# A change to a kernel

A Trainium2 kernel in Tile for eight cores. Each change is traced through the code before it is run; then its result is given, and at the end why.

## The inputs

From the reference program:

~~~python
D_MODEL = 2048
BATCH = 1
SEQ = 512
DEPTH = 2
GRID_W = 64
CTX_LEN = 256
D_MLSTM = D_MODEL // 2
N_MLSTM_HEADS = 4
MLSTM_HEAD_DIM = D_MLSTM // N_MLSTM_HEADS
MLSTM_CHUNK = 64
QK_CONV = 3
N_DIR = 2
D_POOL = D_MODEL - D_MLSTM
POOL_WINDOWS = (2, 4, 8, 16)
N_POOL_GROUPS = len(POOL_WINDOWS)
POOL_GROUP_DIM = D_POOL // N_POOL_GROUPS
N_GATE = 2 * N_DIR * N_MLSTM_HEADS
N_IN_EVEN = 5 * D_MLSTM + N_GATE + 2 * D_POOL
EVEN_SPLITS = (D_MLSTM, 2 * D_MLSTM, 3 * D_MLSTM, 4 * D_MLSTM, 5 * D_MLSTM,
               5 * D_MLSTM + N_GATE, 5 * D_MLSTM + N_GATE + D_POOL)
D_SGU = D_MODEL
N_SGU_HEADS = 8
SGU_HEAD_DIM = D_SGU // N_SGU_HEADS
SGU_CHUNK = 128
N_IN_ODD = 3 * D_SGU
N_EVEN = (DEPTH + 1) // 2
N_ODD = DEPTH // 2
DEEPNORM_ALPHA = (2.0 * DEPTH) ** 0.25
DEEPNORM_BETA = (8.0 * DEPTH) ** -0.25
LN_EPS = 1e-5
kernel_name = "hybrid_mlstm_pool_sgu_deepnorm_prefix"
_drawn_inputs = setup_float32
def setup_float32(seed: int = 0) -> dict:
    key = jax.random.key(0)
    ks = jax.random.split(key, 24)
    def nrm(k, shape, s):
        return jax.random.normal(k, shape, jnp.float32) * s
    d = D_MODEL
    fgate_base = jnp.linspace(3.0, 6.0, N_MLSTM_HEADS, dtype=jnp.float32)
    return {
        "x": nrm(ks[0], (BATCH, SEQ, d), 1.0),
        "c": nrm(ks[1], (BATCH, d), 1.0),
        "ctx": nrm(ks[2], (BATCH, CTX_LEN, d), 1.0),
        "c_ctx": nrm(ks[3], (d,), 1.0),
        "ada_w": nrm(ks[4], (DEPTH, d, 3 * d), 0.5 * d ** -0.5),
        "ada_b": nrm(ks[5], (DEPTH, 3 * d), 0.02),
        "post_ln_g": 1.0 + nrm(ks[6], (DEPTH, d), 0.05),
        "post_ln_b": nrm(ks[7], (DEPTH, d), 0.02),
        "w_in_even": nrm(ks[8], (N_EVEN, d, N_IN_EVEN), d ** -0.5),
        "conv_qk": nrm(ks[9], (N_EVEN, QK_CONV, 2 * D_MLSTM), QK_CONV ** -0.5),
        "b_igate": nrm(ks[10], (N_EVEN, N_DIR, N_MLSTM_HEADS), 0.1),
        "b_fgate": fgate_base + nrm(ks[11], (N_EVEN, N_DIR, N_MLSTM_HEADS), 0.1),
        "mh_norm_g": 1.0 + nrm(ks[12], (N_EVEN, D_MLSTM), 0.05),
        "pool_w": nrm(ks[13], (N_EVEN, N_POOL_GROUPS, POOL_GROUP_DIM, POOL_GROUP_DIM), POOL_GROUP_DIM ** -0.5),
        "pool_scale": 1.0 + nrm(ks[14], (N_EVEN, D_POOL), 0.1),
        "w_out_even": nrm(ks[15], (N_EVEN, D_MLSTM + D_POOL, d), DEEPNORM_BETA * (D_MLSTM + D_POOL) ** -0.5),
        "w_in_odd": nrm(ks[16], (N_ODD, d, N_IN_ODD), d ** -0.5),
        "sgu_ln_g": 1.0 + nrm(ks[17], (N_ODD, D_SGU), 0.05),
        "sgu_ln_b": nrm(ks[18], (N_ODD, D_SGU), 0.02),
        "w_sp": nrm(ks[19], (N_ODD, N_SGU_HEADS, SGU_CHUNK, SGU_CHUNK), SGU_CHUNK ** -0.5),
        "b_sp": 1.0 + nrm(ks[20], (N_ODD, N_SGU_HEADS, SGU_CHUNK), 0.1),
        "w_out_odd": nrm(ks[21], (N_ODD, D_SGU, d), DEEPNORM_BETA * D_SGU ** -0.5),
    }
def setup_float32(seed=0):
    import zlib
    import numpy as np
    out = dict(_drawn_inputs(seed))
    spreads = {}
    factors = {'ctx': 8.0,
     'c_ctx': 5.511,
     'ada_b': 5.491,
     'conv_qk': 127.835,
     'b_igate': 200.0,
     'b_fgate': 3.694,
     'mh_norm_g': 8.0,
     'pool_scale': 8.0,
     'sgu_ln_g': 8.0,
     'sgu_ln_b': 47.264,
     'b_sp': 7.679}
    for name, (base, spread) in spreads.items():
        noise = np.random.default_rng([zlib.crc32(name.encode()), seed]).standard_normal(out[name].shape)
        drawn = base * np.exp(spread * noise) if base else spread * noise
        out[name] = __import__('jax').numpy.asarray(drawn.astype(out[name].dtype))
    for name, factor in factors.items():
        out[name] = (out[name] * factor).astype(out[name].dtype)
    return out
def setup_inputs():
    return {k: jnp.asarray(v).astype(jnp.bfloat16) for k, v in setup_float32(0).items()}
~~~

## The kernel

This version passes the check below. Parts that the changes do not touch are left out, as marked.

~~~python
import math
import numpy as np
from concourse import bass, mybir
from concourse.kernels.custom_comms.operand import DstId, remote_transfer
from concourse.libnrt import (
    TRN2_NUM_CORES_PER_NODE as NODE,
    PhysicalAddress,
    get_dma_mask_from_physical,
    logical_to_physical_core_id,
)
BF = mybir.dt.bfloat16
F32 = mybir.dt.float32
# ... lines 13 to 15 left out
ALPHA = (2.0 * 2) ** 0.25
EPS = 1e-5
# ... lines 18 to 30 left out
def kernel(tc, ins, outs):
    nc = tc.nc
    P = 128
# ... lines 34 to 40 stand in the diff
    win_d = ins["w_in_even"][0].rearrange("(k p) n -> p k n", p=P)
    wod_d = ins["w_in_odd"][0].rearrange("(k p) n -> p k n", p=P)
    wout0_d = ins["w_out_even"][0].rearrange("(k p) n -> p k n", p=P)
    wout1_d = ins["w_out_odd"][0].rearrange("(k p) n -> p k n", p=P)
    sbp = tc.sbuf_pool(name="sb", bufs=1)
    psp = tc.psum_pool(name="ps", bufs=8)
    with sbp as sb, psp as ps, tc.manual_schedule(engines={mybir.EngineType.PE}):
        def T(shape, dt, name, **kw):
            return sb.tile(shape, dt, name=name, **kw)
        def bank(name, shape=None, dt=F32):
            return ps.tile(shape or [P, 512], dt, name=name, tag="b")
        xl = [T([P, 8, 512], BF, f"xl{j}") for j in range(2)]
        xc = T([P, 8, 2, 256], BF, "xc")
        qk_o = T([P, 1280], BF, "qk_o")
        r_o = T([P, 512], BF, "r_o")
        hs_o = T([P, 8], F32, "hs_o")
        yp_all = T([P, 8, 512], BF, "yp_all")
# ... lines 58 to 74 stand in the diff
        xs = T([P, 6, 256], BF, "xs")
        nc.scalar.dma_start(
            out=xs[:, 2:6, :], in_=x_d.rearrange("(a p) n -> p a n", p=P)[:, :, bass.ds(apid * 256, 256)]
        )
        nc.scalar.dma_start(
            out=xs[:, 0:2, :], in_=ctx_d.rearrange("(a p) n -> p a n", p=P)[:, :, bass.ds(apid * 256, 256)]
        )
        ada0 = T([P, 16, 2, 256], BF, "ada0", tag="W0")
        ada_v = ada_d.rearrange("l (k p) (s n) -> l p k s n", p=P, s=3)
# ... lines 84 to 89 left out
        adab_r = T([1, 2, 3, 256], BF, "adab_r")
# ... lines 91 to 96 left out
        bg_r = T([1, 2, 2, 4], BF, "bg_r")
# ... lines 98 to 100 left out
        wk, wq = wkq[:, 0, :, :], wkq[:, 1, :, :]
        wvug = T([P, 16, 260], BF, "wvug", tag="W3")
        woz = T([P, 16, 256], BF, "woz", tag="W4")
        wzp = T([P, 16, 128], BF, "wzp")
        wg = T([P, 16, 16], BF, "wg")
        ptab = T([P, P], F32, "ptab")
# ... lines 107 to 109 left out
        def load(out, in_, gate=None):
            if gate is not None:
                eng, d, s_ = gate
                if eng is nc.scalar:
                    eng.copy(d, s_)
                else:
                    eng.tensor_copy(d, s_)
            nc.sync.dma_start(out=out, in_=in_)
        def win(c0, n=128):
            return win_d[:, :, bass.ds(pid * 128 + c0, n)]
        load(wg[:], win_d[:, :, 5120:5136])
        load(wk, win(1024))
        idb = T([P, P], BF, "idb")
        idrev = T([P, 2 * P], F32, "idrev")
        ident, rev = idrev[:, :P], idrev[:, P:]
        nc.vector.memset(idb[:], 0.0)
        nc.vector.memset(idrev[:], 0.0)
        for t_, cm, base in ((idb[:], -1, 0), (ident, -1, 0), (rev, 1, -(P - 1))):
# ... lines 128 to 133 stand in the diff
        nc.gpsimd.memset(ones_p[:], 1.0)
        ones_f = T([P, P], F32, "ones_f")
# ... lines 136 to 154 left out
        vaug = T([P, 6, 130], BF, "vaug")
        nc.gpsimd.memset(vaug[:, :, 128:130], 2.0)
        lnln = T([P, 1], F32, "lnln")
# ... lines 158 to 160 left out
        sil = T([P, 16, 2], BF, "sil")
        nc.scalar.activation(sil[:].rearrange("p k s -> p s k"), cT_ps[:].rearrange("p (s k) -> p s k", s=2), ACT.Silu)
        cols = T([P, 16], F32, "cols")
        xT = T([P, 2, 768], BF, "xT", tag="xT")
        for j in range(2):
            tp = bank(f"xt{j}", [P, 768], BF)
# ... lines 167 to 170 left out
        for s in range(2):
            for j in range(2):
                pt = ps4[2 * s + j]
# ... lines 174 to 217 left out
        for i, nm in enumerate(("sgu_ln_g", "sgu_ln_b", "post_ln_g", "post_ln_b")):
# ... lines 219 to 222 left out
        with tc.collective(
            replica_groups=GROUPS, shared_outs=[t[:] for t in shared], sems=len(RECV)
        ) as cc:
            sem_of = dict(zip(RECV, cc.sems))
            def gather(name, dst, src, pattern):
                s = sem_of[name]
                inc = cc.remote_dma_broadcast_einops(dst, src, remote_sem=s, repeat=pattern)
                cc.wait_inc(s, inc, acquire=[dst])
            def to_partner(name, dst, src):
                s = sem_of[name]
                n = 0
                for arm in tc.SwitchCoreId([mybir.EngineType.Pool], n=4 * NODE):
                    me = arm.logical % 8
                    peer = arm.logical - me + (me ^ 1)
                    phys = logical_to_physical_core_id(peer, arm.node_id_4, trn_type="TRN2")
                    pa = PhysicalAddress.from_phys(phys)
                    mask = get_dma_mask_from_physical(arm.pa.phys, phys)
                    n = bin(mask).count("1")
                    assert n == 16
                    cc.remote_dma_fused([
                        remote_transfer(
                            dst_ids=[DstId(rid=pa.rid, pnc=pa.pnc)], dma_engine_mask=mask,
                            remote_sem=s.sem, src=src, dst=dst,
                        )
                    ])
                cc.wait_inc(s, n, acquire=[dst])
            gather("xl0", xl[0][:], xm_l[0][:], "R p f -> S p R f")
            gather("xl1", xl[1][:], xm_l[1][:], "R p f -> S p R f")
            gather("xc", xc[:], xm_c[:], "R p j f -> S p R j f")
            def kmm(out, lhsT_f, rhs_f, first=True, last=True, js=(0, 1)):
                ks = [(r, j) for j in js for r in range(8)]
                for i, (r, j) in enumerate(ks):
                    nc.tensor.matmul(
# ... lines 256 to 264 stand in the diff
                nc.scalar.activation(c1[:], src[:, 0:n], ACT.Copy, scale=cols[:, t0 + 1 : t0 + 2])
                nc.vector.scalar_tensor_tensor(
                    c1[:, 1:n], src[:, 0 : n - 1], cols[:, t0 : t0 + 1], c1[:, 1:n], mult, add
                )
                nc.vector.scalar_tensor_tensor(
# ... lines 270 to 297 stand in the diff
                nc.vector.tensor_copy(g2t[:, 0, p0 : p0 + 2, :], pt[:, :, c0 : c0 + 4 : 2])
                for b in range(2):
                    nc.vector.tensor_copy(g2t[:, 1, p1 + b, :], pt[:, 1 - b, c0 + 1 : c0 + 4 : 2])
            u_sb = T([P, 4, 128], BF, "u_sb")
            for a in range(2):
                pt = bank(f"ug{a}", [P, 2, 132])
# ... lines 304 to 308 left out
                put_gates(pt, 0, 2 + 2 * a, 4 - 2 * a)
                nc.scalar.copy(u_sb[:, 2 * a : 2 * a + 2, :], pt[:, :, 4:132])
            vc_ps = bank("vc_ps", [P, 2, 132])
            for b in range(2):
                kmm(vc_ps[:, b, :], lambda r, j: xc[:, r, j, b * 128 : b * 128 + 128],
                    lambda r, j: wvug[:, 2 * r + j, 0:132], last=False)
                nc.tensor.matmul(vc_ps[:, b, :], lhsT=ones_r[:], rhs=bg[:, 0:132], start=False, stop=True)
            put_gates(vc_ps, 128, 0, 0)
# ... lines 317 to 323 stand in the diff
                nc.vector.tensor_tensor_scan(
                    ex[:, d, 1:6], ones_f[:, 0:5], spl[:, d, 0:5], 0.0, mult, add
                )
            v_ps = bank("v_ps")
            def v_block(t):
                kmm(v_ps[:, t * 128 : t * 128 + 128], lambda r, j: xl[j][:, r, t * 128 : t * 128 + 128],
                    lambda r, j: wvug[:, 2 * r + j, 0:128])
# ... lines 331 to 337 stand in the diff
                                 start=True, stop=True)
            r_s = T([P, 512], BF, "r_s")
            nc.scalar.copy(r_s[:], rt_ps[:])
            to_partner("r", r_o[:], r_s[:])
            v_block(2)
            nf_ps = bank("nf_ps", [P, 2, 6])
# ... lines 344 to 385 left out
            mc_ps = bank("mc_ps", [P, 2, 12])
            for d in range(2):
                nc.tensor.matmul(mc_ps[:, d, :], lhsT=(m12 if d == 0 else m12r)[:], rhs=ident[0:12, 0:12], start=True, stop=True)
# ... lines 389 to 396 stand in the diff
            for s in range(6):
                for d in range(2):
# ... lines 399 to 415 left out
                    pf[d][s] = w
            g3 = vaug[0:1, 2, 0:1]
            adag0 = T([P, 16, 256], BF, "adag0", tag="W5")
# ... lines 419 to 424 stand in the diff
            nc.vector.scalar_tensor_tensor(gzp[:], tzp[:], 1.0, zp_ps[:], add, mult)
            c2_ps = bank("c2_ps", [P, 10], BF)
            nc.tensor.transpose(c2_ps[:], rows2[:], idb[0:10, 0:10])
            nc.vector.tensor_copy(cols[:, 6:16], c2_ps[:])
            hcols = T([P, 2], F32, "hcols")
            nc.vector.tensor_scalar(hcols[:], cols[:, 6:8], 0.5, None, mult)
            yp_ps = bank("yp_ps")
            nc.tensor.matmul(yp_ps[:], lhsT=pw[:, 0, :], rhs=r_s[:], start=True, stop=False)
            nc.tensor.matmul(yp_ps[:], lhsT=pw[:, 1, :], rhs=r_o[:], start=False, stop=True)
# ... lines 434 to 439 stand in the diff
                pt = bank(f"oz{t}", [P, 256])
                kmm(pt[:], lambda r, j: xl[j][:, r, t * 128 : t * 128 + 128], lambda r, j: woz[:, 2 * r + j, :])
                nc.scalar.activation(th_o[:, t, :], pt[:, 0:128], ACT.Tanh, scale=0.5)
                tz = T([P, 128], BF, "tz", tag="tz", bufs=2)
                nc.scalar.activation(tz[:], pt[:, 128:256], ACT.Tanh, scale=0.5)
                nc.vector.scalar_tensor_tensor(gz[:, t, :], tz[:], 1.0, pt[:, 128:256], add, mult)
            def s_block(s):
                sp = bank(f"s{s}")
                nc.tensor.matmul(sp[:], lhsT=qk[:, 512 + s * 128 : 640 + s * 128], rhs=qk[:, 0:512], start=True, stop=False)
                nc.tensor.matmul(sp[:], lhsT=qk_o[:, 512 + s * 128 : 640 + s * 128], rhs=qk_o[:, 0:512], start=False, stop=True)
                for d in range(2):
                    lo, hi = rng[d, s]
                    nc.vector.tensor_tensor(pf[d][s][:, lo:hi], sp[:, lo:hi], pf[d][s][:, lo:hi], mult)
# ... lines 453 to 457 left out
            s_block(3)
            oz_block(2)
# ... lines 460 to 526 stand in the diff
                    nc.tensor.matmul(cps[:, j : j + 1], lhsT=adab_r[:, l, 2, j * 128 : j * 128 + 128], rhs=ones_r[:, 0:1],
                                     start=True, stop=False)
                    for k in range(16):
# ... lines 530 to 536 stand in the diff
                                     rhs=ident, start=True, stop=True)
                g = T([P, 256], F32, f"gate_s{nm}")
# ... lines 539 to 589 stand in the diff
                    nc.tensor.matmul(op[t][:], lhsT=yp_all[:, r, t * 128 : t * 128 + 128], rhs=wout0[:, 8 + r, :],
                                     start=r == 0, stop=False)
            op_p(0)
# ... lines 593 to 716 stand in the diff
~~~

## The check

Each version is built for the chip and then run in the instruction-level simulator with its race detector on. The run must end, and the outputs must be finite and agree with the reference within bounds. A version can fail by a data race, a semaphore race, a deadlock, NaN or inf, wrong values, a read of memory that it has not written, or a refusal by the build. The simulator fills memory that was never written with NaN and refuses most reads of bytes that still belong to an earlier tile. Tile gives a tile its slot at its first write; tiles of one tag take their slots in the order in which the code first writes them, while other ready work may be reordered; a deadlock over slots is found when the kernel is built.

## Change 1, to the kernel above

~~~diff
--- before.py
+++ after.py
@@ -34,7 +34,6 @@
     mult, add, sub = ALU.mult, ALU.add, ALU.subtract
     pid = nc.sync.partition_id()
     apid = nc.scalar.partition_id()
-    vpid = nc.vector.partition_id()
     pooltab_d = nc.inline_tensor(_pool_tables(), name="pooltab")
     x_d, ctx_d = ins["x"][0], ins["ctx"][0]
     ada_d = ins["ada_w"]
@@ -58,17 +57,19 @@
         ym_b = T([P, 2, 8, 256], BF, "ym_b")
         s0_all = [T([P, 8, 4], F32, f"s0_all{h}") for h in range(2)]
         sv_all = [T([P, 8, 4], F32, f"sv_all{h}") for h in range(2)]
-        s1_all = [T([P, 8, 4], F32, f"s1_all{h}") for h in range(2)]
+        s1_all = [T([P, 8, 2], F32, f"s1_all{t}") for t in range(4)]
         shared = [*xl, xc, qk_o, r_o, hs_o, yp_all, ym_b, *s0_all, *sv_all, *s1_all]
         ym_all = [ym_b[:, h, :, :] for h in range(2)]
-        x1_all = [t[:].rearrange("p r (j f) -> p r j f", j=2) for t in xl]
-        y1_all = [
-            yp_all[:].rearrange("p r (j f) -> p r j f", j=2),
-            ym_b[:].rearrange("p h r f -> p (h r f)").rearrange("p (r j f) -> p r j f", r=8, j=2),
+        def by_tile(ap):
+            return ap.rearrange("p (b r j f) -> p b r j f", b=2, r=8, j=2)
+        x1_all = [by_tile(t[:].rearrange("p r f -> p (r f)")) for t in xl]
+        y1_all = [by_tile(yp_all[:].rearrange("p r f -> p (r f)")), by_tile(ym_b[:].rearrange("p h r f -> p (h r f)"))]
+        fin_all = [
+            b_.rearrange("p (b r n) -> p b r n", b=2, r=8)
+            for b_ in (xc[:].rearrange("p r j f -> p (r j f)"), xl[0][:].rearrange("p r f -> p (r f)"))
         ]
-        fin_all = [xc[:], xl[0][:].rearrange("p r (j f) -> p r j f", j=2)]
-        RECV = ("xl0", "xl1", "xc", "qk", "r", "hs", "yp", "ym0", "ym1", "s00", "s01", "x10", "x11",
-                "sv0", "sv1", "y10", "y11", "s10", "s11", "fin0", "fin1")
+        RECV = ("xl0", "xl1", "xc", "qk", "r", "hs", "yp", "ym0", "ym1", "s00", "s01", "sv0", "sv1",
+                *(f"{n}{t}" for n in ("x1", "y1", "s1", "fin") for t in range(4)))
         crow = T([32, P], BF, "crow")
         nc.sync.dma_start(out=crow[0:16, :], in_=ins["c"][0].rearrange("(k p) -> k p", p=P))
         nc.sync.dma_start(out=crow[16:32, :], in_=ins["c_ctx"].rearrange("(k p) -> k p", p=P))
@@ -128,6 +129,8 @@
             nc.gpsimd.affine_select(
                 out=t_, in_=t_, pattern=[[1, P]], compare_op=ALU.not_equal, fill=1.0, base=base, channel_multiplier=cm
             )
+        bg = T([1, 260], BF, "bg")
+        nc.vector.memset(bg[:], 0.0)
         ones_r = T([1, P], BF, "ones_r")
         nc.vector.memset(ones_r[:], 1.0)
         ones_p = T([P, P], BF, "ones_p")
@@ -256,9 +259,7 @@
                         out, lhsT=lhsT_f(r, j), rhs=rhs_f(r, j),
                         start=first and i == 0, stop=last and i == len(ks) - 1,
                     )
-            k_ps, q_ps = bank("k_ps"), bank("q_ps")
-            for pt, w in ((k_ps, wk), (q_ps, wq)):
-                kmm(pt[:], lambda r, j: w[:, 2 * r + j, :], lambda r, j: xl[j][:, r, :])
+            k_ps, kc_ps, q_ps = bank("k_ps"), bank("kc_ps"), bank("q_ps")
             qk = T([P, 1280], BF, "qk")
             def conv_silu(dst, src, n, t0):
                 c1 = T([P, n], F32, "cv", tag=f"cv{n}", bufs=2)
@@ -270,28 +271,26 @@
                     c1[:, 0 : n - 1], src[:, 1:n], cols[:, t0 + 2 : t0 + 3], c1[:, 0 : n - 1], mult, add
                 )
                 nc.scalar.activation(dst, c1[:], ACT.Silu)
+            kmm(k_ps[:], lambda r, j: wk[:, 2 * r + j, :], lambda r, j: xl[j][:, r, :])
             conv_silu(qk[:, 768:1280], k_ps, 512, 3)
-            conv_silu(qk[:, 0:512], q_ps, 512, 0)
-            kc_ps = bank("kc_ps")
             kmm(kc_ps[:, 0:256], lambda r, j: wk[:, 2 * r + j, :], lambda r, j: xc[:, r, j, :])
             conv_silu(qk[:, 512:768], kc_ps, 256, 3)
+            kmm(q_ps[:], lambda r, j: wq[:, 2 * r + j, :], lambda r, j: xl[j][:, r, :])
+            conv_silu(qk[:, 0:512], q_ps, 512, 0)
+            to_partner("qk", qk_o[:], qk[:])
             g2 = qk[0:1, 512:513]
             load(wzp[:], win(6160), (nc.scalar, wzp[0:1, 0, 0:1], g2))
             load(woz[:, :, 0:128], win(3072), (nc.scalar, woz[0:1, 0, 0:1], g2))
             load(woz[:, :, 128:256], win(4096), (nc.scalar, woz[0:1, 0, 128:129], g2))
-            to_partner("qk", qk_o[:], qk[:])
-            for k2 in range(1):
-                nc.vector.tensor_copy(
-                    wvug[:, :, 128:132],
-                    wg[:].rearrange("p k (j h) -> p k j h", h=4)[:, :, :, bass.ds(vpid // 2, 1)].rearrange(
-                        "p k j o -> p k (j o)"
-                    ),
-                )
-            bg = T([1, 260], BF, "bg")
-            nc.vector.memset(bg[:], 0.0)
-            nc.vector.tensor_copy(
+            nc.scalar.copy(
+                wvug[:, :, 128:132],
+                wg[:].rearrange("p k (j h) -> p k j h", h=4)[:, :, :, bass.ds(apid // 2, 1)].rearrange(
+                    "p k j o -> p k (j o)"
+                ),
+            )
+            nc.scalar.copy(
                 bg[:, 128:132],
-                bg_r[:].rearrange("p a b h -> p (a b) h")[:, :, bass.ds(vpid // 2, 1)].rearrange("p j o -> p (j o)"),
+                bg_r[:].rearrange("p a b h -> p (a b) h")[:, :, bass.ds(apid // 2, 1)].rearrange("p j o -> p (j o)"),
             )
             g2t = T([P, 2, 6, 2], F32, "g2t")
             def put_gates(pt, c0, p0, p1):
@@ -317,7 +316,7 @@
             nc.scalar.copy(vaug[:, 0:2, 0:128], vc_ps[:, :, 0:128])
             spl = T([P, 2, 6], F32, "spl")
             warm = T([1, 2], F32, "warm")
-            nc.scalar.activation(warm[:, 0:1], qk[0:1, 512:513], ACT.Softplus)
+            nc.scalar.activation(warm[:, 0:1], qk[0:1, 0:1], ACT.Softplus)
             nc.scalar.activation(spl[:], g2t[:, :, :, 1], ACT.Softplus, scale=-1.0)
             nc.scalar.activation(warm[:, 1:2], spl[0:1, 0, 0:1], ACT.Exp, scale=-1.0)
             for d in range(2):
@@ -331,7 +330,7 @@
             v_block(0)
             v_block(1)
             ptab_b = T([P, P], BF, "ptab_b")
-            nc.gpsimd.tensor_copy(ptab_b[:], ptab[:])
+            nc.vector.tensor_copy(ptab_b[:], ptab[:])
             rt_ps = bank("rt_ps")
             for t in range(4):
                 nc.tensor.matmul(rt_ps[:, t * 128 : t * 128 + 128], lhsT=u_sb[:, t, :], rhs=ptab_b[:],
@@ -389,8 +388,9 @@
             fa = T([P, 2, 4], F32, "fa")
             for d in range(2):
                 nc.vector.tensor_tensor(fa[:, d, :], nf[:, d, 2:6], mc_ps[:, d, 6 * d + 2 : 6 * d + 6], sub)
-            flp = T([P, 2, 4], F32, "flp")
-            nc.scalar.activation(flp[:], fa[:], ACT.Exp, bias=lnln[:])
+            flp = T([P, 4, 2], F32, "flp")
+            nc.scalar.activation(flp[:, :, 0], fa[:, 0, :], ACT.Exp, bias=lnln[:])
+            nc.scalar.activation(flp[:, :, 1], fa[:, 1, ::-1], ACT.Exp, bias=lnln[:])
             zp_part(12, 16)
             pf = [[None] * 6, [None] * 6]
             rng = {}
@@ -419,6 +419,18 @@
             load(adag0[:], ada_v[0, :, :, 2, bass.ds(pid * 256, 256)], (nc.scalar, adag0[0:1, 0, 0:1], g3))
             wout0 = T([P, 16, 256], BF, "wout0")
             load(wout0[:], wout0_d[:, :, bass.ds(pid * 256, 256)], (nc.scalar, wout0[0:1, 0, 0:1], g3))
+            ada1 = T([P, 16, 2, 256], BF, "ada1", tag="W0")
+            for q in range(2):
+                load(ada1[:, :, q, :], ada_v[1, :, :, q, bass.ds(pid * 256, 256)], (nc.scalar, ada1[0:1, 0, q, 0:1], g3))
+            wsp = T([P, P], BF, "wsp")
+            nc.sync.dma_start(out=wsp[:], in_=ins["w_sp"][0][bass.ds(pid, 1), :, :].rearrange("o p n -> p (o n)"))
+            bsp_r = T([1, P], BF, "bsp_r")
+            nc.sync.dma_start(out=bsp_r[:], in_=ins["b_sp"][0][bass.ds(pid, 1), :])
+            pln = T([P, 4, 256], BF, "pln")
+            for i, (nm, l) in enumerate((("post_ln_g", 0), ("post_ln_b", 0), ("post_ln_g", 1), ("post_ln_b", 1))):
+                nc.sync.dma_start(
+                    out=pln[:, i, :], in_=ins[nm][l, bass.ds(pid * 256, 256)].partition_broadcast(P)
+                )
             tzp = T([P, 512], BF, "tzp")
             nc.scalar.activation(tzp[:], zp_ps[:], ACT.Tanh, scale=0.5)
             gzp = T([P, 512], F32, "gzp", tag="gzp")
@@ -434,6 +446,13 @@
             yp = T([P, 512], BF, "yp")
             nc.vector.scalar_tensor_tensor(yp[:], yp_ps[:], hcols[:, 1:2], gzp[:], mult, mult)
             gather("yp", yp_all[:], yp[:], "R p f -> S p R f")
+            g5 = yp[0:1, 0:1]
+            wod = wod_d.rearrange("p k (b n) -> p k b n", b=3)
+            wodv = T([P, 16, 256], BF, "wodv", tag="W2")
+            wodu = T([P, 16, 256], BF, "wodu", tag="W3")
+            wodz = T([P, 16, 256], BF, "wodz", tag="W4")
+            load(wodv[:], wod[:, :, 1, bass.ds(pid * 256, 256)], (nc.vector, wodv[0:1, 0, 0:1], g5))
+            load(wodu[:], wod[:, :, 0, bass.ds(pid * 256, 256)], (nc.vector, wodu[0:1, 0, 0:1], g5))
             th_o = T([P, 4, 128], BF, "th_o")
             gz = T([P, 4, 128], BF, "gz")
             def oz_block(t):
@@ -460,67 +479,61 @@
             s_block(4)
             s_block(5)
             oz_block(3)
-            g4 = gz[0:1, 0, 0:1]
-            ada1 = T([P, 16, 2, 256], BF, "ada1", tag="W0")
-            for s in range(2):
-                load(ada1[:, :, s, :], ada_v[1, :, :, s, bass.ds(pid * 256, 256)], (nc.vector, ada1[0:1, 0, s, 0:1], g4))
-            wsp = T([P, P], BF, "wsp")
-            nc.sync.dma_start(out=wsp[:], in_=ins["w_sp"][0][bass.ds(pid, 1), :, :].rearrange("o p n -> p (o n)"))
-            bsp_r = T([1, P], BF, "bsp_r")
-            nc.sync.dma_start(out=bsp_r[:], in_=ins["b_sp"][0][bass.ds(pid, 1), :])
-            pln = T([P, 4, 256], BF, "pln")
-            for i, (nm, l) in enumerate((("post_ln_g", 0), ("post_ln_b", 0), ("post_ln_g", 1), ("post_ln_b", 1))):
-                nc.sync.dma_start(
-                    out=pln[:, i, :], in_=ins[nm][l, bass.ds(pid * 256, 256)].partition_broadcast(P)
-                )
-            g5 = gz[0:1, 1, 0:1]
-            wod = wod_d.rearrange("p k (b n) -> p k b n", b=3)
-            wodv = T([P, 16, 256], BF, "wodv", tag="W2")
-            load(wodv[:], wod[:, :, 1, bass.ds(pid * 256, 256)], (nc.vector, wodv[0:1, 0, 0:1], g5))
+            ms_all = tc.manual_schedule(engines={
+                mybir.EngineType.Activation, mybir.EngineType.DVE, mybir.EngineType.Pool})
+            ms_all.__enter__()
             hs = T([P, 4, 2], F32, "hs")
             h2 = T([P, 4, 128], F32, "h2", tag="h2")
             junk = T([P, 256], BF, "junk", bufs=2)
-            for t in range(4):
-                pv = [bank(f"pv{t}{d}", [P, 129]) for d in range(2)]
+            hf = T([P, 4, 128], F32, "hf")
+            pvs, rdens = [], []
+            def pv_block(t):
+                pv = bank(f"pv{t}", [P, 2, 129])
                 for d in range(2):
                     ss = [0, 1] + ([2 + i for i in range(t + 1)] if d == 0 else [2 + i for i in range(t, 4)])
                     for i, s in enumerate(ss):
-                        nc.tensor.matmul(pv[d][:], lhsT=pf[d][s][:, t * 128 : t * 128 + 128], rhs=vaug[:, s, 0:129],
+                        nc.tensor.matmul(pv[:, d, :], lhsT=pf[d][s][:, t * 128 : t * 128 + 128], rhs=vaug[:, s, 0:129],
                                          start=i == 0, stop=i == len(ss) - 1)
+                dq = T([P, 2], F32, "dq", tag="dq", bufs=2)
+                nc.vector.tensor_copy(dq[:], pv[:, :, 128])
                 den = T([P, 2], F32, "den", tag="den", bufs=2)
-                for d in range(2):
-                    dq = T([P, 1], F32, "dq", tag="dq", bufs=2)
-                    nc.vector.tensor_copy(dq[:], pv[d][:, 128:129])
-                    nc.vector.scalar_tensor_tensor(den[:, d : d + 1], dq[:], -1.0, dq[:], mult, ALU.max)
-                for d in range(2):
-                    pl = t if d == 0 else 3 - t
-                    nc.vector.tensor_tensor(den[:, d : d + 1], den[:, d : d + 1], flp[:, d, pl : pl + 1], ALU.max)
-                rden = T([P, 2], F32, "rden", tag="rden", bufs=2)
+                nc.vector.scalar_tensor_tensor(den[:], dq[:], -1.0, dq[:], mult, ALU.max)
+                nc.vector.tensor_tensor(den[:], den[:], flp[:, t, :], ALU.max)
+                rden = T([P, 2], F32, f"rden{t}")
                 nc.vector.reciprocal(rden[:], den[:])
-                hf = T([P, 128], F32, "hf", tag="hf", bufs=2)
-                nc.scalar.activation(hf[:], pv[0][:, 0:128], ACT.Copy, scale=rden[:, 0:1])
-                nc.vector.scalar_tensor_tensor(hf[:], pv[1][:, 0:128], rden[:, 1:2], hf[:], mult, add)
-                nc.vector.scalar_tensor_tensor(h2[:, t, :], th_o[:, t, :], 1.0, hf[:], add, mult,
+                nc.scalar.activation(hf[:, t, :], pv[:, 0, 0:128], ACT.Copy, scale=rden[:, 0:1])
+                pvs.append(pv)
+                rdens.append(rden)
+            def pv_join(t):
+                nc.vector.scalar_tensor_tensor(hf[:, t, :], pvs[t][:, 1, 0:128], rdens[t][:, 1:2], hf[:, t, :], mult, add)
+                nc.vector.scalar_tensor_tensor(h2[:, t, :], th_o[:, t, :], 1.0, hf[:, t, :], add, mult,
                                                accum_out=hs[:, t, 0:1])
                 nc.scalar.activation(junk[:, 0:128], h2[:, t, :], ACT.Square, accum_out=hs[:, t, 1:2])
+            pv_block(0)
+            pv_block(1)
+            pv_join(0)
+            pv_block(2)
+            pv_join(1)
+            pv_block(3)
+            pv_join(2)
+            pv_join(3)
             to_partner("hs", hs_o[:], hs[:].rearrange("p a b -> p (a b)"))
-            def mean_rstd(tot, n, cnt, nm):
+            def stats(tot, n, cnt, nm):
                 mu = T([P, n], F32, f"mu_{nm}")
                 nc.vector.tensor_scalar(mu[:], tot[:, :, 0], 1.0 / cnt, None, mult)
                 ms = T([P, n], F32, f"ms_{nm}")
                 nc.vector.tensor_tensor(ms[:], mu[:], mu[:], mult)
                 ve = T([P, n], F32, f"ve_{nm}")
-                nc.vector.tensor_scalar(ve[:], tot[:, :, 1], 1.0 / cnt, EPS, mult, add)
-                nc.vector.tensor_tensor(ve[:], ve[:], ms[:], sub)
-                nc.vector.tensor_scalar(ve[:], ve[:], EPS, None, ALU.max)
+                nc.vector.scalar_tensor_tensor(ve[:], tot[:, :, 1], 1.0 / cnt, ms[:], mult, sub)
+                nc.vector.tensor_scalar(ve[:], ve[:], 0.0, EPS, ALU.max, add)
                 rs = T([P, n], F32, f"rs_{nm}")
                 nc.gpsimd.tensor_tensor(rs[:], ve[:], mhalf[:, 0:n], ALU.pow)
                 return mu, rs
-            htot = T([P, 4, 2], F32, "htot")
-            nc.vector.tensor_tensor(
-                htot[:].rearrange("p a b -> p (a b)"), hs[:].rearrange("p a b -> p (a b)"), hs_o[:], add
-            )
-            hmu, hrs = mean_rstd(htot, 4, 256.0, "h")
+            def allsum(dst, src_all):
+                nc.vector.tensor_reduce(
+                    dst[:].rearrange("p a b -> p (a b)"), src_all[:].rearrange("p r f -> p f r"),
+                    axis=mybir.AxisListType.X, op=add,
+                )
             def gate_row(ada_t, l, nm):
                 cps = bank(f"gc{nm}", [P, 2])
                 for j in range(2):
@@ -530,7 +543,7 @@
                         nc.tensor.matmul(cps[:, j : j + 1], lhsT=ada_t[:, k, j * 128 : j * 128 + 128],
                                          rhs=sil[:, k, 0:1], start=False, stop=k == 15)
                 cg = T([P, 2], F32, f"cg{nm}")
-                nc.vector.tensor_copy(cg[:], cps[:])
+                nc.scalar.copy(cg[:], cps[:])
                 pt = bank(f"gate{nm}", [P, 256])
                 for j in range(2):
                     nc.tensor.matmul(pt[:, j * 128 : j * 128 + 128], lhsT=cg[:, j : j + 1].to_broadcast([P, P]),
@@ -539,51 +552,29 @@
                 nc.scalar.copy(g[:], pt[:])
                 return g
             gate0 = gate_row(adag0, 0, "0")
-            m1 = []
-            for s in range(2):
-                for j in range(2):
-                    pt = bank(f"ada1_{s}{j}", [P, 1])
-                    nc.tensor.matmul(pt[:], lhsT=adab_r[:, 1, s, j * 128 : j * 128 + 128], rhs=ones_r[:, 0:1],
-                                     start=True, stop=False)
-                    for k in range(16):
-                        nc.tensor.matmul(pt[:], lhsT=ada1[:, k, s, j * 128 : j * 128 + 128], rhs=sil[:, k, 0:1],
-                                         start=False, stop=k == 15)
-                    m1.append(pt)
-            acol1 = T([P, 2], F32, "acol1")
-            bcol1 = T([P, 2], F32, "bcol1")
-            for j in range(2):
-                sc1 = T([P, 1], F32, f"sc1_{j}")
-                nc.vector.tensor_scalar(sc1[:], m1[2 + j][:], 1.0, None, add)
-                nc.vector.tensor_tensor(acol1[:, j : j + 1], sc1[:], cols[:, 12 + j : 13 + j], mult)
-                nc.vector.tensor_tensor(bcol1[:, j : j + 1], sc1[:], cols[:, 14 + j : 15 + j], mult)
-                nc.vector.tensor_tensor(bcol1[:, j : j + 1], bcol1[:, j : j + 1], m1[j][:], add)
-            aplg = T([P, 2, 256], F32, "aplg")
-            nc.gpsimd.tensor_scalar(aplg[:], pln[:, 0:2, :], ALPHA, 0.0, mult, add)
             wt_ps = bank("wt_ps", [P, P], BF)
             nc.tensor.transpose(wt_ps[:], wsp[:], idb[:])
             wspT = T([P, P], BF, "wspT")
             nc.scalar.copy(wspT[:], wt_ps[:])
-            rw_ps = bank("rw_ps", [P, 2, P])
-            nc.tensor.matmul(rw_ps[:, 0, :], lhsT=ones_p[:], rhs=wspT[:], start=True, stop=True)
-            nc.tensor.matmul(rw_ps[:, 1, :], lhsT=ones_r[:], rhs=bsp_r[:], start=True, stop=True)
-            bspb = T([P, P], F32, "bspb")
-            nc.scalar.copy(bspb[:], rw_ps[:, 1, :])
-            rr = T([P, 2, P], F32, "rr")
-            for j in range(2):
-                nc.vector.scalar_tensor_tensor(rr[:, j, :], rw_ps[:, 0, :], cols[:, 10 + j : 11 + j], bspb[:], mult, add)
-            ax1 = [T([P, 2, 256], F32, f"ax1_{h}", tag=("h2", "gzp")[h]) for h in range(2)]
+            htot = T([P, 4, 2], F32, "htot")
+            nc.vector.tensor_tensor(
+                htot[:].rearrange("p a b -> p (a b)"), hs[:].rearrange("p a b -> p (a b)"), hs_o[:], add
+            )
+            hmu, hrs = stats(htot, 4, 256.0, "h")
+            hd = T([P, 4, 128], F32, "hd")
+            for t in range(4):
+                nc.vector.scalar_tensor_tensor(hd[:, t, :], h2[:, t, :], hmu[:, t : t + 1], gz[:, t, :], sub, mult)
             def ym_half(hh):
                 ym_ps = bank(f"ymT{hh}", [P, 256], BF)
                 for b in range(2):
                     t = 2 * hh + b
-                    hn = T([P, 128], F32, "hn", tag="hn", bufs=2)
-                    nc.vector.tensor_scalar(hn[:], h2[:, t, :], hmu[:, t : t + 1], hrs[:, t : t + 1], sub, mult)
                     ym = T([P, 128], BF, "ym", tag="ym", bufs=2)
-                    nc.vector.tensor_tensor(ym[:], hn[:], gz[:, t, :], mult)
+                    nc.vector.tensor_scalar(ym[:], hd[:, t, :], hrs[:, t : t + 1], None, mult)
                     nc.tensor.transpose(ym_ps[:, b * 128 : b * 128 + 128], ym[:], idb[:])
                 ymT = T([P, 256], BF, f"ymT_s{hh}")
                 nc.scalar.activation(ymT[:], ym_ps[:], ACT.Copy, scale=hcols[:, 0:1])
                 gather(f"ym{hh}", ym_all[hh], ymT[:], "R p f -> S p R f")
+                return ymT
             op = [bank(f"op{t}", [P, 256]) for t in range(4)]
             def op_p(t):
                 for r in range(8):
@@ -593,124 +584,175 @@
             op_p(1)
             ym_half(0)
             op_p(2)
-            ym_half(1)
+            ymT = ym_half(1)
             op_p(3)
-            g7 = hrs[0:1, 0:1]
-            wodu = T([P, 16, 256], BF, "wodu", tag="W3")
-            wodz = T([P, 16, 256], BF, "wodz", tag="W4")
-            load(wodz[:], wod[:, :, 2, bass.ds(pid * 256, 256)], (nc.vector, wodz[0:1, 0, 0:1], g7))
-            load(wodu[:], wod[:, :, 0, bass.ds(pid * 256, 256)], (nc.vector, wodu[0:1, 0, 0:1], g7))
+            load(wodz[:], wod[:, :, 2, bass.ds(pid * 256, 256)], (nc.scalar, wodz[0:1, 0, 0:1], ymT[0:1, 0:1]))
             def resid(o_ps, gate, res, scale, z, st):
                 t1 = T([P, 256], F32, "t1", tag="t1", bufs=2)
                 nc.vector.tensor_tensor(t1[:], o_ps, gate[:], mult)
                 nc.vector.scalar_tensor_tensor(z, res, scale, t1[:], mult, add, accum_out=st[:, 0:1])
                 jk = T([P, 256], BF, "jk", tag="jk", bufs=2)
                 nc.scalar.activation(jk[:], z, ACT.Square, accum_out=st[:, 1:2])
-            def allsum(dst, src_all):
-                nc.vector.tensor_reduce(
-                    dst[:].rearrange("p a b -> p (a b)"), src_all[:].rearrange("p r f -> p f r"),
-                    axis=mybir.AxisListType.X, op=add,
-                )
             zzs = [T([P, 2, 256], F32, f"zz{h}", tag="cv512", bufs=2) for h in range(2)]
             st0 = [T([P, 2, 2], F32, f"st0_{h}") for h in range(2)]
-            xhs, x1ms = [None] * 2, [None] * 2
-            def op_m(hh):
-                for b in range(2):
-                    t = 2 * hh + b
-                    for r in range(8):
-                        nc.tensor.matmul(op[t][:], lhsT=ym_all[hh][:, r, b * 128 : b * 128 + 128], rhs=wout0[:, r, :],
-                                         start=False, stop=r == 7)
-                    resid(op[t][:], gate0, xs[:, 2 + t, :], ALPHA, zzs[hh][:, b, :], st0[hh][:, b, :])
-                gather(f"s0{hh}", s0_all[hh][:], st0[hh][:].rearrange("p a b -> p (a b)"), "R p f -> S p R f")
-            def x1_half(hh):
+            ax1 = [T([P, 2, 256], F32, f"ax1_{h}", tag=("h2", "gzp")[h]) for h in range(2)]
+            def op_m(t):
+                hh, b = divmod(t, 2)
+                for r in range(8):
+                    nc.tensor.matmul(op[t][:], lhsT=ym_all[hh][:, r, b * 128 : b * 128 + 128], rhs=wout0[:, r, :],
+                                     start=False, stop=r == 7)
+                resid(op[t][:], gate0, xs[:, 2 + t, :], ALPHA, zzs[hh][:, b, :], st0[hh][:, b, :])
+                if b == 1:
+                    gather(f"s0{hh}", s0_all[hh][:], st0[hh][:].rearrange("p a b -> p (a b)"), "R p f -> S p R f")
+            def ln0(hh):
                 tot = T([P, 2, 2], F32, f"tot0_{hh}")
                 allsum(tot, s0_all[hh])
-                mu, rs = mean_rstd(tot, 2, 2048.0, f"l0{hh}")
+                mu, rs = stats(tot, 2, 2048.0, f"l0{hh}")
                 xh = T([P, 2, 256], BF, f"xh{hh}")
                 for b in range(2):
                     nc.vector.tensor_scalar(xh[:, b, :], zzs[hh][:, b, :], mu[:, b : b + 1], rs[:, b : b + 1], sub, mult)
-                x1m = T([P, 2, 256], BF, f"x1m{hh}")
+                return xh
+            def x1_send(xh, t):
+                b = t % 2
+                tp = bank(f"x1t{t}", [P, 2, 128], BF)
+                x1m = T([P, 2, 128], BF, f"x1m{t}")
                 for j in range(2):
-                    tp = bank(f"x1t{hh}{j}", [P, 256], BF)
-                    for b in range(2):
-                        nc.tensor.transpose(tp[:, b * 128 : b * 128 + 128], xh[:, b, j * 128 : j * 128 + 128], idb[:])
-                    nc.scalar.activation(x1m[:, j, :], tp[:], ACT.Identity, scale=acol1[:, j : j + 1], bias=bcol1[:, j : j + 1])
-                gather(f"x1{hh}", x1_all[hh], x1m[:], "R p j f -> S p R j f")
-                for b in range(2):
-                    nc.gpsimd.tensor_tensor(ax1[hh][:, b, :], xh[:, b, :], aplg[:, 0, :], mult)
-                    nc.gpsimd.tensor_tensor(ax1[hh][:, b, :], ax1[hh][:, b, :], aplg[:, 1, :], add)
+                    nc.tensor.transpose(tp[:, j, :], xh[:, b, j * 128 : j * 128 + 128], idb[:])
+                for j in range(2):
+                    nc.scalar.activation(x1m[:, j, :], tp[:, j, :], ACT.Identity, scale=acol1[:, j : j + 1], bias=bcol1[:, j : j + 1])
+                gather(f"x1{t}", x1_all[t // 2][:, b], x1m[:], "R p j f -> S p R j f")
                 return x1m
             op_m(0)
             op_m(1)
-            x1m = x1_half(0)
-            x1m = x1_half(1)
-            g6 = x1m[0:1, 0, 0:1]
+            op_m(2)
+            m1 = []
+            for s in range(2):
+                pt = bank(f"ada1_{s}", [P, 2])
+                for j in range(2):
+                    nc.tensor.matmul(pt[:, j : j + 1], lhsT=adab_r[:, 1, s, j * 128 : j * 128 + 128], rhs=ones_r[:, 0:1],
+                                     start=True, stop=False)
+                    if s == 1:
+                        nc.tensor.matmul(pt[:, j : j + 1], lhsT=ones_r[:], rhs=ones_r[:, 0:1], start=False, stop=False)
+                    for k in range(16):
+                        nc.tensor.matmul(pt[:, j : j + 1], lhsT=ada1[:, k, s, j * 128 : j * 128 + 128],
+                                         rhs=sil[:, k, 0:1], start=False, stop=k == 15)
+                m1.append(pt)
+            acol1 = T([P, 2], F32, "acol1")
+            bcol1 = T([P, 2], F32, "bcol1")
+            nc.vector.tensor_tensor(acol1[:], m1[1][:], cols[:, 12:14], mult)
+            nc.vector.tensor_tensor(bcol1[:], m1[1][:], cols[:, 14:16], mult)
+            nc.vector.tensor_tensor(bcol1[:], bcol1[:], m1[0][:], add)
+            aplg = T([P, 2, 256], F32, "aplg")
+            nc.gpsimd.tensor_scalar(aplg[:], pln[:, 0:2, :], ALPHA, 0.0, mult, add)
+            xh = ln0(0)
+            x1_send(xh, 0)
+            x1_send(xh, 1)
+            op_m(3)
+            xh1 = ln0(1)
+            x1_send(xh1, 2)
+            x1m = x1_send(xh1, 3)
+            for t in range(4):
+                b = t % 2
+                nc.gpsimd.tensor_tensor(ax1[t // 2][:, b, :], (xh, xh1)[t // 2][:, b, :], aplg[:, 0, :], mult)
+                nc.gpsimd.tensor_tensor(ax1[t // 2][:, b, :], ax1[t // 2][:, b, :], aplg[:, 1, :], add)
             adag1 = T([P, 16, 256], BF, "adag1", tag="W5")
-            load(adag1[:], ada_v[1, :, :, 2, bass.ds(pid * 256, 256)], (nc.vector, adag1[0:1, 0, 0:1], g6))
+            load(adag1[:], ada_v[1, :, :, 2, bass.ds(pid * 256, 256)], (nc.scalar, adag1[0:1, 0, 0:1], x1m[0:1, 0, 0:1]))
             wout1 = T([P, 16, 256], BF, "wout1", tag="W0")
-            load(wout1[:], wout1_d[:, :, bass.ds(pid * 256, 256)], (nc.vector, wout1[0:1, 0, 0:1], g6))
-            gate1 = gate_row(adag1, 1, "1")
+            load(wout1[:], wout1_d[:, :, bass.ds(pid * 256, 256)], (nc.scalar, wout1[0:1, 0, 0:1], x1m[0:1, 0, 0:1]))
+            rw_ps = bank("rw_ps", [P, 2, P])
+            nc.tensor.matmul(rw_ps[:, 0, :], lhsT=ones_p[:], rhs=wspT[:], start=True, stop=True)
+            nc.tensor.matmul(rw_ps[:, 1, :], lhsT=ones_r[:], rhs=bsp_r[:], start=True, stop=True)
+            bspb = T([P, P], F32, "bspb")
+            nc.scalar.copy(bspb[:], rw_ps[:, 1, :])
+            rr = T([P, 2, P], F32, "rr")
+            for j in range(2):
+                nc.vector.scalar_tensor_tensor(rr[:, j, :], rw_ps[:, 0, :], cols[:, 10 + j : 11 + j], bspb[:], mult, add)
             def kmm1(out, lhsT_f, rhs_f):
-                for i, (r, j) in enumerate([(r, j) for j in range(2) for r in range(8)]):
+                for i, (r, j) in enumerate([(r, j) for r in range(8) for j in range(2)]):
                     nc.tensor.matmul(out, lhsT=lhsT_f(r, j), rhs=rhs_f(r, j), start=i == 0, stop=i == 15)
-            for hh in range(2):
-                X = x1_all[hh]
-                v_sb = T([P, 2, 256], F32, f"v_sb{hh}", tag=f"G{hh}")
-                sv = T([P, 2, 2], F32, f"sv{hh}")
-                for b in range(2):
-                    vp = bank(f"v1_{hh}{b}", [P, 256])
-                    kmm1(vp[:], lambda r, j: X[:, r, j, b * 128 : b * 128 + 128], lambda r, j: wodv[:, 2 * r + j, :])
-                    nc.scalar.activation(v_sb[:, b, :], vp[:], ACT.Copy, accum_out=sv[:, b, 0:1])
-                    nc.scalar.activation(junk[:], vp[:], ACT.Square, accum_out=sv[:, b, 1:2])
-                gather(f"sv{hh}", sv_all[hh][:], sv[:].rearrange("p a b -> p (a b)"), "R p f -> S p R f")
+            v_sb = [T([P, 2, 256], F32, f"v_sb{h}", tag=f"G{h}") for h in range(2)]
+            sv = [T([P, 2, 2], F32, f"sv{h}") for h in range(2)]
+            for t in range(4):
+                hh, b = divmod(t, 2)
+                vp = bank(f"v1_{t}", [P, 256])
+                kmm1(vp[:], lambda r, j: x1_all[hh][:, b, r, j, :], lambda r, j: wodv[:, 2 * r + j, :])
+                nc.scalar.activation(v_sb[hh][:, b, :], vp[:], ACT.Copy, accum_out=sv[hh][:, b, 0:1])
+                nc.scalar.activation(junk[:], vp[:], ACT.Square, accum_out=sv[hh][:, b, 1:2])
+                if b == 1:
+                    gather(f"sv{hh}", sv_all[hh][:], sv[hh][:].rearrange("p a b -> p (a b)"), "R p f -> S p R f")
+            vhs = [None] * 2
+            def ln_v(hh):
                 tot = T([P, 2, 2], F32, f"totv_{hh}")
                 allsum(tot, sv_all[hh])
-                mu, rs = mean_rstd(tot, 2, 2048.0, f"v{hh}")
+                mu, rs = stats(tot, 2, 2048.0, f"v{hh}")
                 vh = T([P, 2, 256], BF, f"vh{hh}")
                 for b in range(2):
-                    nc.vector.tensor_scalar(vh[:, b, :], v_sb[:, b, :], mu[:, b : b + 1], rs[:, b : b + 1], sub, mult)
-                y1 = T([P, 2, 256], BF, f"y1_{hh}")
-                for j in range(2):
-                    zp_ = bank(f"z1_{hh}{j}", [P, 256])
-                    kmm1(zp_[:], lambda r, jj: wodz[:, 2 * r + jj, j * 128 : j * 128 + 128], lambda r, jj: X[:, r, jj, :])
-                    sz = T([P, 256], F32, "sz", tag="sz", bufs=2)
-                    nc.scalar.activation(sz[:], zp_[:], ACT.Silu)
-                    up_ = bank(f"u1_{hh}{j}", [P, 256])
-                    kmm1(up_[:], lambda r, jj: wodu[:, 2 * r + jj, j * 128 : j * 128 + 128], lambda r, jj: X[:, r, jj, :])
-                    uz = T([P, 256], F32, "uz", tag="uz", bufs=2)
-                    nc.vector.tensor_tensor(uz[:], up_[:], sz[:], mult)
-                    sp_ = bank(f"sp_{hh}{j}", [P, 2, 128])
-                    for b in range(2):
-                        nc.tensor.matmul(sp_[:, b, :], lhsT=vh[:, b, j * 128 : j * 128 + 128], rhs=wspT[:], start=True, stop=True)
-                    s1 = T([P, 2, 128], F32, "s1", tag="s1", bufs=2)
-                    for b in range(2):
-                        nc.vector.scalar_tensor_tensor(s1[:, b, :], sp_[:, b, :], cols[:, 8 + j : 9 + j], rr[:, j, :], mult, add)
-                    nc.vector.tensor_tensor(y1[:, j, :], s1[:].rearrange("p a b -> p (a b)"), uz[:], mult)
-                gather(f"y1{hh}", y1_all[hh], y1[:], "R p j f -> S p R j f")
-            out_v = outs[0][0]
-            for hh in range(2):
-                Y = y1_all[hh]
-                st = T([P, 2, 2], F32, f"st1_{hh}")
-                z2 = T([P, 2, 256], F32, f"z2_{hh}", tag=f"G{2 + hh}")
+                    nc.vector.tensor_scalar(vh[:, b, :], v_sb[hh][:, b, :], mu[:, b : b + 1], rs[:, b : b + 1], sub, mult)
+                vhs[hh] = vh
+            def zu(hh, j):
+                X = x1_all[hh]
+                zp_ = bank(f"z1_{hh}{j}", [P, 2, 128])
+                kmm1(zp_[:], lambda r, jj: wodz[:, 2 * r + jj, j * 128 : j * 128 + 128], lambda r, jj: X[:, :, r, jj, :])
+                sz = T([P, 2, 128], F32, "sz", tag="sz", bufs=2)
+                nc.scalar.activation(sz[:], zp_[:], ACT.Silu)
+                up_ = bank(f"u1_{hh}{j}", [P, 2, 128])
+                kmm1(up_[:], lambda r, jj: wodu[:, 2 * r + jj, j * 128 : j * 128 + 128], lambda r, jj: X[:, :, r, jj, :])
+                uz = T([P, 2, 128], F32, f"uz{j}")
+                nc.vector.tensor_tensor(uz[:], up_[:], sz[:], mult)
+                return uz
+            def mix(hh, uzs):
+                sps = []
+                for b in range(2):
+                    sp_ = bank(f"sp_{hh}{b}", [P, 2, 128])
+                    for j in range(2):
+                        nc.tensor.matmul(sp_[:, j, :], lhsT=vhs[hh][:, b, j * 128 : j * 128 + 128], rhs=wspT[:], start=True, stop=True)
+                    sps.append(sp_)
                 for b in range(2):
                     t = 2 * hh + b
-                    o1 = bank(f"o1_{t}", [P, 256])
-                    kmm1(o1[:], lambda r, j: Y[:, r, j, b * 128 : b * 128 + 128], lambda r, j: wout1[:, 2 * r + j, :])
-                    resid(o1[:], gate1, ax1[hh][:, b, :], 1.0, z2[:, b, :], st[:, b, :])
-                gather(f"s1{hh}", s1_all[hh][:], st[:].rearrange("p a b -> p (a b)"), "R p f -> S p R f")
-                tot = T([P, 2, 2], F32, f"tot1_{hh}")
-                allsum(tot, s1_all[hh])
-                mu, rs = mean_rstd(tot, 2, 2048.0, f"l1{hh}")
-                fo = T([P, 2, 256], BF, f"fo{hh}")
-                for b in range(2):
-                    xh2 = T([P, 256], F32, "xh2", tag="xh2", bufs=2)
-                    nc.vector.tensor_scalar(xh2[:], z2[:, b, :], mu[:, b : b + 1], rs[:, b : b + 1], sub, mult)
-                    nc.vector.tensor_tensor(xh2[:], xh2[:], pln[:, 2, :], mult)
-                    nc.vector.tensor_tensor(fo[:, b, :], xh2[:], pln[:, 3, :], add)
-                gather(f"fin{hh}", fin_all[hh], fo[:], "R p a f -> S p R a f")
-                for b in range(2):
-                    t = 2 * hh + b
-                    nc.sync.dma_start(
-                        out=out_v[t * 128 : t * 128 + 128, :].rearrange("p (r n) -> p r n", r=8),
-                        in_=fin_all[hh][:, :, b, :],
-                    )
+                    s1 = T([P, 2, 128], F32, "s1", tag="s1", bufs=2)
+                    y1 = T([P, 2, 128], BF, f"y1_{t}")
+                    for j in range(2):
+                        nc.vector.scalar_tensor_tensor(s1[:, j, :], sps[b][:, j, :], cols[:, 8 + j : 9 + j], rr[:, j, :], mult, add)
+                        nc.vector.tensor_tensor(y1[:, j, :], s1[:, j, :], uzs[j][:, b, :], mult)
+                    gather(f"y1{t}", y1_all[hh][:, b], y1[:], "R p j f -> S p R j f")
+            ln_v(0)
+            uzs = [zu(0, 0), zu(0, 1)]
+            mix(0, uzs)
+            gate1 = gate_row(adag1, 1, "1")
+            ln_v(1)
+            uzs = [zu(1, 0), zu(1, 1)]
+            mix(1, uzs)
+            out_v = outs[0][0]
+            z2 = [T([P, 256], F32, f"z2_{t}", tag=f"G{2 + t // 2}{t % 2}") for t in range(4)]
+            st1 = [T([P, 1, 2], F32, f"st1_{t}") for t in range(4)]
+            def o1(t):
+                hh, b = divmod(t, 2)
+                o_ = bank(f"o1_{t}", [P, 256])
+                kmm1(o_[:], lambda r, j: y1_all[hh][:, b, r, j, :], lambda r, j: wout1[:, 2 * r + j, :])
+                resid(o_[:], gate1, ax1[hh][:, b, :], 1.0, z2[t][:], st1[t][:, 0, :])
+                gather(f"s1{t}", s1_all[t][:], st1[t][:].rearrange("p a b -> p (a b)"), "R p f -> S p R f")
+                nc.vector.tensor_tensor(z2[t][:], z2[t][:], pln[:, 2, :], mult)
+            def ln1(t):
+                hh, b = divmod(t, 2)
+                tot = T([P, 1, 2], F32, f"tot1_{t}")
+                allsum(tot, s1_all[t])
+                mu, rs = stats(tot, 1, 2048.0, f"l1{t}")
+                nm = T([P, 1], F32, f"nm{t}")
+                nc.vector.scalar_tensor_tensor(nm[:], mu[:], -1.0, rs[:], mult, mult)
+                w = T([P, 256], F32, "w_ln", tag="w_ln", bufs=2)
+                nc.vector.scalar_tensor_tensor(w[:], pln[:, 2, :], nm[:], pln[:, 3, :], mult, add)
+                fo = T([P, 256], BF, f"fo{t}")
+                nc.vector.scalar_tensor_tensor(fo[:], z2[t][:], rs[:], w[:], mult, add)
+                gather(f"fin{t}", fin_all[hh][:, b], fo[:], "R p n -> S p R n")
+                nc.sync.dma_start(
+                    out=out_v[t * 128 : t * 128 + 128, :].rearrange("p (r n) -> p r n", r=8), in_=fin_all[hh][:, b]
+                )
+            o1(0)
+            o1(1)
+            ln1(0)
+            o1(2)
+            ln1(1)
+            o1(3)
+            ln1(2)
+            ln1(3)
+            ms_all.__exit__(None, None, None)
~~~

### Trace

1. Hunks in order.
 - `vpid` removed.
 - `s1_all` becomes four [P,8,2] tiles. The `x1_all`, `y1_all` and `fin_all` views become tile-major, and `RECV` is relisted.
 - `bg` and its memset move up.
 - The k, kc, q order changes, and the gate copies move to `nc.scalar` with `apid`.
 - `warm` source; `ptab_b` on DVE; `flp` becomes [P,4,2].
 - `ada1` (W0), `wsp`, `bsp_r` and `pln` load earlier; `wodv` (W2) and `wodu` (W3) load after `yp`.
 - A manual order for Activation, DVE and Pool begins after `oz_block(3)`.
 - `pv` is one bank per t; `stats` is rewritten; `hd` is new.
 - Layer 1 is split into four tiles, with new sends, `uz{j}`, `z2` tags G20 to G31 and a fused last norm.

2. Do the views fit? `xl` is 8*512 = 4096 elements; `by_tile` needs 2*8*2*128 = 4096. `yp_all` has 4096, `ym_b` has 2*8*256 = 4096, `xc` has 8*2*256 = 4096, and `fin_all` needs 2*8*256 = 4096. A send `x1_all[t // 2][:, b]` is [P,8,2,128] from a source [P,2,128] under `"R p j f -> S p R j f"`. For t=3 that is `xl[1]`, b=1, elements 2048 to 4095, clear of t=2. `fin` sends [P,256] into [P,8,256]. All agree.

3. Has each send its own semaphore? `RECV` holds 11 + 2 + 16 = 29 names; `sems=len(RECV)` follows it. Keys asked for include `s0{hh}`, `sv{hh}`, `x1{t}`, `y1{t}`, `s1{t}`, `fin{t}`; each is listed and used once. `s10` and `s00` do not collide. No two transfers share a wait.

4. Can a remote write reach a buffer that a peer still reads? `x10` goes into `xl[0]`, which the peer's `oz_block(3)` reads. The sender reaches `x1_send` only after `allsum(tot, s0_all[0])`, thus after the peer's `s00`. The peer sends that after `resid` of op[1], whose matmuls follow `oz_block(3)` in the manual PE order; the Trainium skill's TensorE page says matmuls start and complete in program order. For t=2 the gate is `s01`, later still.
 `y10` goes into `yp_all`; its sender has `sv0` from the peer, whose `v1_1` follows every `op_p`. `y12` goes into `ym_b` after `sv1`, which follows `op_m(3)`.
 `fin2` goes into `xl[0]` after `s12`, sent after `o1(2)`, which follows `zu(0, ...)`. `fin0` goes into `xc`, read last for `vc_ps`. Every reuse has a message between.

5. Gate columns. Is `bg` written before use? The memset covers all 260 columns, then `nc.scalar.copy(bg[:, 128:132], ...)`, then the matmul on `bg[:, 0:132]`. `apid` is the scalar engine's id, so an ACT operand uses an ACT register. `apid // 2` gives 0 to 3 over h=4, the same selection as `vpid // 2`. Whether an omitted line names `vpid` cannot be seen.

6. Convolution. k, then kc, then q: destinations 768:1280, 512:768, 0:512 with taps 3, 3, 0, as before. `to_partner("qk", ...)` now follows all three. `g2` reads column 512, written by the kc activation.

7. `flp`. The old index for d=1 was 3 - t. The new `fa[:, 1, ::-1]` puts `fa[:,1,3-t]` at `flp[:,t,1]`: t=0 takes 3, t=3 takes 0. Values agree. The reversed innermost step is an access pattern with step -1; the VectorE pages name step -1 as a normal case, while for ACT operands and the builder's slicing nothing printed decides. A residual doubt.

8. `pv` in one bank: 2*129*4 = 1032 bytes, under 2048. d=0 runs to `stop` before d=1 starts; d=1's start clears the bank's bits but not its data (the Trainium skill's PSUM page), and nothing accumulates into d=0 any more. ACT reads `pv[:, 0, 0:128]` while DVE also reads the bank; Tile serializes same-bank pairs. The two `m1` columns follow the same pattern, j=0 closed before j=1 opens.

9. `m1` with s=1: the extra matmul `lhsT=ones_r[:]` by `ones_r[:, 0:1]` adds 1 on all 128 partitions, replacing the `sc1` add. `acol1` and `bcol1` each take one PSUM input, which is legal for VectorE.

10. `stats`: ve = E2 - mu², clamped at 0, plus EPS. The old form was max(E2 + EPS - mu², EPS), which is equal. For n=1, `tot[:, :, 0]` is [P,1] and `mhalf[:, 0:1]` is inside the width used for n=4.
 Last norm: z*g*rs + (g*(-mu*rs) + b) equals ((z-mu)*rs)*g + b. The in-place `z2` multiply comes after the Square that fills `st1`, in trace order, so Tile makes DVE wait for ACT. `hd*hrs` equals the old `hn*gz`.

11. Slots under the manual order. W0: `ada1` follows `ada0`; `wout1`'s first ACT write comes after the `m1` matmuls in code. W5: `adag1` follows `gate_row(adag0)`. W4: `wodz` is declared early but first written after `ym_half(1)`, past `oz_block(3)`. W3: `wodu` is gated by `yp`; the last visible `wvug` reads are the v blocks, where `v_block(3)` is not printed. h2 and gzp: `ax1` is first written after `hd` and `yp`. `uz0` is written for hh=0, read in `mix(0)`, then rewritten in `zu(1, 0)`: one slot is enough.
 PSUM: three `pv` tiles at most unjoined; later four `op` plus one or two `ymT`; then `op[3]`, two `m1` and two `x1t`. Eight are never exceeded in these stretches.

12. Could the in-order queues wait in a circle? DVE runs op_m(0..2), acol1, ln0(0), op_m(3), ln0(1). PE runs the same sequence with the `m1` and x1 transposes between. `ln0(0)` needs `s00`, sent inside op_m(1). Pool sends x1 0 and 1 before it needs op_m(3), and `s01` comes before ln0(1)'s `pow`. Later `o1(1)` is sent before `ln1(0)`. All cores run one order, and every wait is for an earlier code line. No cycle appears.

13. `zu`: the moving operand `X[:, :, r, jj, :]` is [P,2,128], step 2048, into a contiguous [P,2,128] bank: N=256. `mix` multiplies `s1[:, j]` with `uzs[j][:, b]`, the same token tile. `y1` lands as (r, j, f), read by `o1` with `wout1[:, 2*r+j]`. Layouts match.

14. Space: `hf` grows by 1024 bytes, `hd` replaces `hn` for +1024, and `z2` keeps 4096 in all. Whether G2 and G3 or G20 and the others have earlier users is in lines left out; the total cannot be formed.

15. Weighing: no fault was established. The riskiest new access is the tile-wise remote write of `x1` into `xl`, closed by `allsum(tot, s0_all[hh])` ahead of `x1_send`. What remains is builder doubt over `::-1`, the nested manual schedule and hidden tags. The forecast is a pass.

Verdict before the run: it passes the check (chance of passing: 72 in 100).

### Result

The version passed the check.

## Why change 1 passed

A near version failed with a data race:

~~~text
concourse.bass_interp.WorkerRaceCondition: Worker process crashed during simulation: 1 (exit code 1), 2 (exit code 1), 3 (exit code 1), 4 (exit code 1), 5 (exit code 1), 6 (exit code 1), 7 (exit code 1), 8 (exit code 1)
Worker 1 raised bass_rust.RaceCondition: Multi-core race on qk_o_109: prior op issued by core 1, current op issued by core 1 (detected on core 0)
WRITE(qk_o_109) without proper synchronization with prior op WRITE(qk_o_109) that updates collective_3_88 to 16, but this WRITE only waited on collective_3_88 >= 0.
[cut]
~~~

From that version to this one:

~~~diff
--- before.py
+++ after.py
@@ -283,5 +283,4 @@
             load(woz[:, :, 0:128], win(3072), (nc.scalar, woz[0:1, 0, 0:1], g2))
             load(woz[:, :, 128:256], win(4096), (nc.scalar, woz[0:1, 0, 128:129], g2))
-            to_partner("qk", qk_o[:], qk[:])
             nc.scalar.copy(
                 wvug[:, :, 128:132],
~~~

The place that could most easily have broken is the moved send into the partner's `qk_o`. Change 1 puts `to_partner("qk", qk_o[:], qk[:])` right after `conv_silu(qk[:, 0:512], q_ps, 512, 0)` and removes the old call after the `woz` loads.

The near version has one more `to_partner("qk", ...)` after those loads, so `qk_o` is sent twice on one semaphore. The message names exactly that pair: two WRITEs of `qk_o_109`, both issued by core 1 and detected on core 0. The prior one raises `collective_3_88` to 16, which is the `n == 16` asserted in `to_partner`; the second "only waited on collective_3_88 >= 0".

`cc.wait_inc(s, n, acquire=[dst])` does not order them. It only declares the expected count, and the receiving core's later accesses to `qk_o` wait for it. The sender's second remote write is not held.

The rule is that a second remote write of the same bytes of a buffer needs something ordering it after the first. It comes from the message and from how `wait_inc` works.

The passing version sends `qk` once, after all three `conv_silu` calls. The reused receive buffers have messages between uses, such as `allsum(tot, s0_all[hh])` ahead of `x1_send`.

On a chip. No chip run of this version is shown, and a pass in the simulator leaves that open.

The trace in hindsight. Step 3 decided it: 29 names, each sent once, so no receive buffer gets an unordered second write on one semaphore. Step 4 closed the tile-wise reuse of `xl`, `yp_all`, `ym_b` and `xc`.

Step 11 miscounts in "three `pv` tiles at most unjoined": in code order, block 0, 1, join 0, block 2, join 1, block 3, join 2, 3 leaves at most two. In time there may be four, since each block has a bank tile of its own and its matmuls read nothing that a join writes. Four still fit in the eight banks, and the conclusion on banks stands.

Steps 5, 11 and 14 left open lines not printed: other uses of `vpid`, `v_block(3)`, and the space total and earlier tags. The pass settles these for the build and simulator, as it does step 7's doubt about `::-1` and the nested manual schedule.

To carry over. When a change moves a remote send, confirm that the old call is gone and that each receive buffer and its semaphore get one write per use: `wait_inc` on the receiver does not order a sender's second write.
